# Rework of the prologue: split x-norm statistics and scaling across two engines, earlier gains transpose, re-spread x transposes, PE warm-up matmuls

A Trainium2 kernel in raw Bass, reviewed for correctness before it was run.

## The reference

~~~python
import jax, jax.numpy as jnp
from jax import lax
import numpy as np
D_MODEL = 2048
BATCH = 1
SEQ = 256
DEPTH = 1
PLE_DIM = 256
GDN_HEADS = 8
GDN_DK = 128
GDN_DV = 128
GDN_CONV = 4
GDN_CHUNK = 64
MOBA_HEADS = 8
MOBA_DH = 128
MOBA_BLOCK = 256
MOBA_TOPK = 3
MOBA_Q_BLOCK = 64
D_FF = -(-8 * D_MODEL // (3 * 256)) * 256
RMS_EPS = 1e-6
GDN_QK_W = GDN_HEADS * GDN_DK
GDN_V_W = GDN_HEADS * GDN_DV
MOBA_W = MOBA_HEADS * MOBA_DH
MIX_W = GDN_V_W + MOBA_W
IN_SPLITS = (GDN_QK_W, GDN_QK_W, GDN_V_W, GDN_V_W, GDN_HEADS, GDN_HEADS, MOBA_W, MOBA_W, MOBA_W)
IN_W = sum(IN_SPLITS)
CONV_W = 2 * GDN_QK_W + GDN_V_W
kernel_name = "hybrid_gdn_moba_parallel_heads"
def rms_norm(x, w, eps=RMS_EPS):
    x32 = x.astype(jnp.float32)
    y = x32 * lax.rsqrt(jnp.mean(x32 * x32, axis=-1, keepdims=True) + eps)
    return (y * w.astype(jnp.float32)).astype(x.dtype)
def l2_norm(x, eps=1e-6):
    return x * lax.rsqrt(jnp.sum(x * x, axis=-1, keepdims=True) + eps)
def causal_short_conv(x, w):
    K = w.shape[1]
    T = x.shape[1]
    xp = jnp.pad(x, ((0, 0), (K - 1, 0), (0, 0)))
    out = xp[:, 0:T] * w[:, 0]
    for j in range(1, K):
        out = out + xp[:, j:j + T] * w[:, j]
    return out
def chunk_gated_delta_rule(q, k, v, g, beta):
    B, T, H, Dk = q.shape
    Dv = v.shape[-1]
    C = GDN_CHUNK
    NC = T // C
    to_chunks = lambda t: t.reshape(B, NC, C, H, t.shape[-1]).transpose(0, 3, 1, 2, 4)
    q, k, v = to_chunks(q), to_chunks(k), to_chunks(v)
    g = g.reshape(B, NC, C, H).transpose(0, 3, 1, 2)
    beta = beta.reshape(B, NC, C, H).transpose(0, 3, 1, 2)
    gc = jnp.cumsum(g, axis=-1)
    tril = jnp.tril(jnp.ones((C, C), dtype=bool))
    strict = jnp.tril(jnp.ones((C, C), dtype=bool), -1)
    decay = jnp.exp(jnp.where(tril, gc[..., :, None] - gc[..., None, :], -jnp.inf))
    k_beta = k * beta[..., None]
    v_beta = v * beta[..., None]
    A = jnp.where(strict, jnp.einsum('bhncd,bhnsd->bhncs', k_beta, k) * decay, 0.0)
    eye = jnp.eye(C, dtype=A.dtype)
    Tm = lax.linalg.triangular_solve(eye + A, jnp.broadcast_to(eye, A.shape),
                                     left_side=True, lower=True)
    u = jnp.einsum('bhncs,bhnse->bhnce', Tm, v_beta)
    w = jnp.einsum('bhncs,bhnsd->bhncd', Tm, k_beta * jnp.exp(gc)[..., None])
    qk = jnp.where(tril, jnp.einsum('bhncd,bhnsd->bhncs', q, k) * decay, 0.0)
    g_last = gc[..., -1]
    k_dec = k * jnp.exp(g_last[..., None] - gc)[..., None]
    q_dec = q * jnp.exp(gc)[..., None]
    xs = tuple(jnp.moveaxis(t, 2, 0) for t in (q_dec, k_dec, u, w, qk, g_last))
    def step(S, inp):
        q_c, k_c, u_c, w_c, qk_c, gl = inp
        v_new = u_c - jnp.einsum('bhcd,bhde->bhce', w_c, S)
        o_c = jnp.einsum('bhcd,bhde->bhce', q_c, S) + jnp.einsum('bhcs,bhse->bhce', qk_c, v_new)
        S = S * jnp.exp(gl)[..., None, None] + jnp.einsum('bhcd,bhce->bhde', k_c, v_new)
        return S, o_c
    S0 = jnp.zeros((B, H, Dk, Dv), jnp.float32)
    _, o = lax.scan(step, S0, xs)
    return o.transpose(1, 0, 3, 2, 4).reshape(B, T, H, Dv)
def gated_deltanet(q, k, v, z, b, a, conv_w, A_log, dt_bias, norm_w):
    B, T, _ = q.shape
    dtype = q.dtype
    qkv = jax.nn.silu(causal_short_conv(jnp.concatenate([q, k, v], axis=-1), conv_w))
    q, k, v = jnp.split(qkv, [GDN_QK_W, 2 * GDN_QK_W], axis=-1)
    q = l2_norm(q.reshape(B, T, GDN_HEADS, GDN_DK).astype(jnp.float32)) * (GDN_DK ** -0.5)
    k = l2_norm(k.reshape(B, T, GDN_HEADS, GDN_DK).astype(jnp.float32))
    v = v.reshape(B, T, GDN_HEADS, GDN_DV).astype(jnp.float32)
    beta = jax.nn.sigmoid(b.astype(jnp.float32))
    g = -jnp.exp(A_log.astype(jnp.float32)) * jax.nn.softplus(a.astype(jnp.float32) + dt_bias.astype(jnp.float32))
    o = chunk_gated_delta_rule(q, k, v, g, beta)
    zh = z.reshape(B, T, GDN_HEADS, GDN_DV).astype(jnp.float32)
    o = rms_norm(o, norm_w) * jax.nn.silu(zh)
    return o.reshape(B, T, GDN_V_W).astype(dtype)
def moba_attention(q, k, v, q_gain, k_gain):
    B, T, _ = q.shape
    H, D, BLK, QB = MOBA_HEADS, MOBA_DH, MOBA_BLOCK, MOBA_Q_BLOCK
    heads = lambda t: t.reshape(B, T, H, D)
    q = rms_norm(heads(q), q_gain)
    k = rms_norm(heads(k), k_gain)
    v = heads(v)
    Tp = -(-T // BLK) * BLK
    pad = ((0, 0), (0, Tp - T), (0, 0), (0, 0))
    q, k, v = [jnp.pad(t, pad).transpose(0, 2, 1, 3) for t in (q, k, v)]
    NB = Tp // BLK
    kb = k.reshape(B, H, NB, BLK, D)
    vb = v.reshape(B, H, NB, BLK, D)
    k_mean = jnp.mean(kb.astype(jnp.float32), axis=3)
    q_blk = jnp.arange(Tp) // BLK
    gate = jnp.einsum('bhtd,bhnd->bhtn', q.astype(jnp.float32), k_mean)
    past = jnp.arange(NB)[None, :] < q_blk[:, None]
    gate = jnp.where(past, gate, -jnp.inf)
    n_sel = min(MOBA_TOPK, NB)
    _, sel = lax.top_k(gate, n_sel)
    valid = sel < q_blk[:, None]
    NQ = Tp // QB
    q_s = q.reshape(B, H, NQ, QB, D).transpose(2, 0, 1, 3, 4)
    sel_s = sel.reshape(B, H, NQ, QB, n_sel).transpose(2, 0, 1, 3, 4)
    valid_s = valid.reshape(B, H, NQ, QB, n_sel).transpose(2, 0, 1, 3, 4)
    b_ix = jnp.arange(B)[:, None, None, None]
    h_ix = jnp.arange(H)[None, :, None, None]
    scale = D ** -0.5
    def query_block(args):
        qi, q_c, sel_c, valid_c = args
        q0 = qi * QB
        own = q0 // BLK
        k_own = lax.dynamic_index_in_dim(kb, own, axis=2, keepdims=False)
        v_own = lax.dynamic_index_in_dim(vb, own, axis=2, keepdims=False)
        k_sel = kb[b_ix, h_ix, sel_c]
        v_sel = vb[b_ix, h_ix, sel_c]
        s_sel = jnp.einsum('bhqd,bhqnkd->bhqnk', q_c, k_sel, preferred_element_type=jnp.float32) * scale
        s_sel = jnp.where(valid_c[..., None], s_sel, -jnp.inf).reshape(B, H, QB, n_sel * BLK)
        s_own = jnp.einsum('bhqd,bhkd->bhqk', q_c, k_own, preferred_element_type=jnp.float32) * scale
        causal = (own * BLK + jnp.arange(BLK))[None, :] <= (q0 + jnp.arange(QB))[:, None]
        s_own = jnp.where(causal, s_own, -jnp.inf)
        probs = jax.nn.softmax(jnp.concatenate([s_sel, s_own], axis=-1), axis=-1).astype(v.dtype)
        p_sel = probs[..., :n_sel * BLK].reshape(B, H, QB, n_sel, BLK)
        p_own = probs[..., n_sel * BLK:]
        return (jnp.einsum('bhqnk,bhqnkd->bhqd', p_sel, v_sel)
                + jnp.einsum('bhqk,bhkd->bhqd', p_own, v_own))
    o = lax.map(query_block, (jnp.arange(NQ), q_s, sel_s, valid_s))
    o = o.transpose(1, 0, 3, 2, 4).reshape(B, Tp, H * D)
    return o[:, :T]
def setup_inputs(seed: int = 0) -> dict:
    key = jax.random.key(seed)
    ks = jax.random.split(key, 20)
    f32 = jnp.float32
    nrm = lambda k, shape, s: jax.random.normal(k, shape, f32) * s
    gain = lambda k, shape: 1.0 + 0.02 * jax.random.normal(k, shape, f32)
    dt = jnp.exp(jax.random.uniform(ks[6], (DEPTH, GDN_HEADS), f32, np.log(1e-3), np.log(1e-1)))
    return {
        "x": jax.random.normal(ks[0], (BATCH, SEQ, D_MODEL), f32),
        "p": jax.random.normal(ks[1], (DEPTH, BATCH, SEQ, PLE_DIM), f32),
        "attn_norm": gain(ks[2], (DEPTH, D_MODEL)),
        "w_in": nrm(ks[3], (DEPTH, D_MODEL, IN_W), D_MODEL ** -0.5),
        "conv_w": nrm(ks[4], (DEPTH, CONV_W, GDN_CONV), GDN_CONV ** -0.5),
        "A_log": jnp.log(jax.random.uniform(ks[5], (DEPTH, GDN_HEADS), f32, 1.0, 16.0)),
        "dt_bias": dt + jnp.log(-jnp.expm1(-dt)),
        "gdn_norm": gain(ks[7], (DEPTH, GDN_DV)),
        "q_norm": gain(ks[8], (DEPTH, MOBA_DH)),
        "k_norm": gain(ks[9], (DEPTH, MOBA_DH)),
        "w_o": nrm(ks[10], (DEPTH, MIX_W, D_MODEL), MIX_W ** -0.5),
        "ffn_norm": gain(ks[11], (DEPTH, D_MODEL)),
        "w_gate": nrm(ks[12], (DEPTH, D_MODEL, D_FF), D_MODEL ** -0.5),
        "w_up": nrm(ks[13], (DEPTH, D_MODEL, D_FF), D_MODEL ** -0.5),
        "w_down": nrm(ks[14], (DEPTH, D_FF, D_MODEL), D_FF ** -0.5),
        "ple_norm": gain(ks[15], (DEPTH, D_MODEL)),
        "w_ple_gate": nrm(ks[16], (DEPTH, D_MODEL, D_MODEL), D_MODEL ** -0.5),
        "w_ple_proj": nrm(ks[17], (DEPTH, PLE_DIM, D_MODEL), PLE_DIM ** -0.5),
    }
def reference(x, p, attn_norm, w_in, conv_w, A_log, dt_bias, gdn_norm, q_norm, k_norm,
              w_o, ffn_norm, w_gate, w_up, w_down, ple_norm, w_ple_gate, w_ple_proj):
    h = x
    split_at = list(np.cumsum(IN_SPLITS)[:-1])
    for i in range(DEPTH):
        xn = rms_norm(h, attn_norm[i])
        proj = xn @ w_in[i]
        gq, gk, gv, gz, gb, ga, mq, mk, mv = jnp.split(proj, split_at, axis=-1)
        o_gdn = gated_deltanet(gq, gk, gv, gz, gb, ga, conv_w[i], A_log[i], dt_bias[i], gdn_norm[i])
        o_moba = moba_attention(mq, mk, mv, q_norm[i], k_norm[i])
        h = h + jnp.concatenate([o_gdn, o_moba], axis=-1) @ w_o[i]
        hn = rms_norm(h, ffn_norm[i])
        h = h + (jax.nn.silu(hn @ w_gate[i]) * (hn @ w_up[i])) @ w_down[i]
        gate = jax.nn.sigmoid(rms_norm(h, ple_norm[i]) @ w_ple_gate[i])
        h = h + gate * (p[i] @ w_ple_proj[i])
    return h
_drawn_inputs = setup_inputs
def setup_inputs(seed=0):
    import zlib
    import numpy as np
    out = dict(_drawn_inputs(seed))
    spreads = {}
    factors = {'attn_norm': 4.014,
     'gdn_norm': 7.059,
     'q_norm': 8.0,
     'k_norm': 8.0,
     'ffn_norm': 12.793,
     'ple_norm': 200.0,
     'p': 8.0,
     'w_ple_gate': 8.0,
     'w_ple_proj': 8.0}
    for name, (base, spread) in spreads.items():
        noise = np.random.default_rng([zlib.crc32(name.encode()), seed]).standard_normal(out[name].shape)
        drawn = base * np.exp(spread * noise) if base else spread * noise
        out[name] = __import__('jax').numpy.asarray(drawn.astype(out[name].dtype))
    for name, factor in factors.items():
        out[name] = (out[name] * factor).astype(out[name].dtype)
    return out
~~~

## The kernel before

This version passed the check below.

Parts that the change does not touch are left out, as marked.

~~~python
from contextlib import ExitStack
import concourse.bass as bass
from concourse import mybir
ALU = mybir.AluOpType
ACT = mybir.ActivationFunctionType
AX_X = mybir.AxisListType.X
F32 = mybir.dt.float32
F32R = mybir.dt.float32r
P = 128
TOK = 256
NT = TOK // P
D = 2048
KT = D // P
CB = 512
FF = 5632
HEADS = 8
HG = 4
PLE = 256
CONV = 4
EPS = 1e-6
BANKS = 4
RING = 4
KU = 2
LEAD = 3
CHAN = 3 * HEADS
C_Z, C_BA, C_MOBA = 3 * HEADS * P, 4 * HEADS * P, 4 * HEADS * P + 2 * HEADS
LEVELS = 7
NEG = -1e30
UPB = KT // KU
U_PP, B_PP = 0, 0
U_QKV, B_QKV = U_PP + 4, 4
U_Z, B_Z = U_QKV + 6 * UPB, 10
U_MIX, B_MIX = U_Z + 2 * UPB, 12
U_WO, B_WO = U_MIX + 6 * UPB, 18
FF_A, FF_B = 6, 5
U_GUA, B_GUA = U_WO + 4 * UPB, 22
U_DA, B_DA = U_GUA + FF_A * 2 * UPB, 22 + 2 * FF_A
U_GUB, B_GUB = U_DA + 4 * (FF_A * 4 // KU), B_DA + 4
U_DB, B_DB = U_GUB + FF_B * 2 * UPB, B_GUB + 2 * FF_B
U_PG, B_PG = U_DB + 4 * (FF_B * 4 // KU), B_DB + 4
UNITS = U_PG + 4 * UPB
assert not any(u % RING for u in (U_QKV, U_Z, U_MIX, U_WO, U_GUA, U_DA, U_GUB, U_DB, U_PG))
QKV_BLOCKS = [(kind, half) for half in range(2) for kind in range(3)]
H2 = P // 2
SPLIT_STEPS = {f"{n}{l}" for n in "YZ" for l in range(1, LEVELS - 1)} | {f"TT{LEVELS - 2}"}
LATER = {"o_s": "o", "o_n": "o", "rest": "gcrow", "m_sq": "mT", "m_n": "mT"}
def chunk_steps(b):
    steps = ["q_tok", "k_tok", "gcrow", "v_tok", "rest", "gramQ", "gramA"]
    for l in range(1, LEVELS - 1):
        steps += [f"Y{l}", f"Z{l}"]
    steps += [f"TT{LEVELS - 2}", f"Y{LEVELS - 1}", "ZT"]
    if b % 2:
        steps += ["ks", "u", "qs", "o", "rest", "o_s", "rest", "o_n", "rest", "ogT"]
    else:
        steps += ["u", "S", "o", "rest", "o_s", "rest", "rest", "o_n", "rest", "ogT"]
    return [(s, b) for s in steps]
def plan():
    first = [("p", 0)]
    gates = [("baT", 0), ("ba", 0), ("gc", 0)]
    even, odd = chunk_steps(0) + chunk_steps(2), chunk_steps(1) + chunk_steps(3)
    lag = 2
    pairs = [(odd[i - lag:i - lag + 1] if i >= lag else []) + even[i:i + 1] for i in range(len(odd) + lag)]
    at = {u: [[], []] for u in range(UNITS)}
    at[U_PP][1].append(("gains", 0))
    for g in range(KT // 2):
        at[U_QKV - 1 + g // 4][g // 2 % 2].append(("x", g))
    at[U_QKV + 3][1].append(("taps", 0))
    slots = [U_QKV + n * UPB + j for n in range(3, 6) for j in range(4, UPB)] + list(range(U_Z + 4, U_WO - 4))
    for n, steps in enumerate(pairs):
        at[slots[n * len(slots) // len(pairs)]][1] += steps
    for j in range(4):
        for t in range(NT):
            u = U_MIX + (1 + j) * UPB + 2 + t
            at[u][1].append(("m_sq", 2 * j + t))
            at[u + 2][1].append(("m_n", 2 * j + t))
            at[u + 3 + t][0].append(("mT", 2 * j + t))
    for i, u in enumerate((U_WO - 9, U_WO - 6, U_WO - 3, U_WO)):
        for k in range(2):
            at[u][k].append(("sc", 2 * i + k))
            at[u + 2][k].append(("pT", 2 * i + k))
            at[u + 4][k].append(("pv", 2 * i + k))
# ... lines 82 to 98 left out
def build(nc, A):
    FIRST, AT, BANK_OF = plan()
    with ExitStack() as ctx:
        place = [16512]
        def sb(name, shape, dtype=F32, at=None):
            size = 4
            for n in shape[1:]:
# ... lines 106 to 110 left out
        def sem(name):
            return ctx.enter_context(nc.semaphore(name))
        def bank(name):
            return ctx.enter_context(nc.psum_tensor(name, [P, CB], F32))
# ... lines 115 to 120 left out
        KIB = 1024
# ... lines 122 to 128 left out
        G = [{n: sb(f"{n}{c}", [P, HG, P], at=mix + (40 + 12 * c + 2 * i) * KIB) for i, n in enumerate(names)}
# ... lines 130 to 167 left out
        eye = sb("eye", [P, H2])
        causal = sb("causal", [P, 3 * P])
        NROW = 3 * KT + 3
        rows = sb("rows", [NROW, P])
        gains = sb("gains", [P, NROW + 2])
        G_ATTN, G_FFN, G_PLE, G_GDN, G_Q, G_K = 0, KT, 2 * KT, 3 * KT, 3 * KT + 1, 3 * KT + 2
        G_QS, G_OG = NROW, NROW + 1
        convw = sb("convw", [P, CHAN * CONV])
        a_log = sb("a_log", [P, HEADS])
        dt_b = sb("dt_b", [P, HEADS])
        exp_a = sb("exp_a", [P, HEADS])
        sc = {n: sb(n, [P, NT, HEADS]) for n in ("beta", "dt_in", "dt_abs", "dt_exp", "dt_ln", "dt_sum", "g", "gc", "egc")}
        warm = sb("warm", [P, 1])
        half = sb("half", [P, 2 * HEADS])
        root = sb("root", [P, HG])
        x_ss, x_ms, x_rs = (sb(n, [P, NT]) for n in ("x_ss", "x_ms", "x_rs"))
        x_half = sb("x_half", [P, 2])
        q_ss, q_ms, k_ss, k_ms, k_len, k_inv, k_fac, o_ss, o_ms, o_rs = (
            [sb(f"{n}{c}", [P, HG]) for c in range(2)]
            for n in ("q_ss", "q_ms", "k_ss", "k_ms", "k_len", "k_inv", "k_fac", "o_ss", "o_ms", "o_rs"))
        m_ss, m_ms, m_rs = ([sb(f"{n}{t}", [P, HG]) for t in range(NT)] for n in ("m_ss", "m_ms", "m_rs"))
        nmax, psum_p, rsum = ([sb(f"{n}{i}", [P, 2]) for i in range(2)] for n in ("nmax", "psum_p", "rsum"))
        h_ss = [sb(f"h_ss{i}", [P, NT, 4]) for i in range(2)]
        h_s, h_ms, h_rs = ([sb(f"{n}{i}", [P, NT]) for i in range(2)] for n in ("h_s", "h_ms", "h_rs"))
        pair = [[bank(f"pair{i}{t}") for t in range(2)] for i in range(2)]
        bg = [bank(f"bg{i}") for i in range(BANKS)]
        raw_landed = [sem(f"raw_landed{i}") for i in range(RING)]
        hi_ready, lo_ready, unit_used = sem("hi_ready"), sem("lo_ready"), sem("unit_used")
        pair_free = [sem("pair_free0"), sem("pair_free1")]
        bank_full = [sem(f"bank_full{i}") for i in range(BANKS)]
        bank_free = [sem(f"bank_free{i}") for i in range(BANKS)]
        x_landed, p_landed = [[sem(f"x_landed{t}{q}") for q in range(2)] for t in range(NT)], sem("p_landed")
        x_again = [sem(f"x_again{n}") for n in range(4)]
        small_landed, rows_landed, ba_landed = sem("small_landed"), sem("rows_landed"), sem("ba_landed")
        masks_ready, consts_ready, out_landed = sem("masks_ready"), sem("consts_ready"), sem("out_landed")
        x_sq, x_rstd, x_scaled = [sem("x_sq0"), sem("x_sq1")], sem("x_rstd"), sem("x_scaled")
        x_part, taps_landed = sem("x_part"), sem("taps_landed")
        gain_s, x_hi, p_hi, ba_hi, ba_lo = sem("gain_s"), sem("x_hi"), sem("p_hi"), sem("ba_hi"), sem("ba_lo")
        tap3, taps, conv_sig = sem("tap3"), sem("taps"), sem("conv_sig")
        beta_ready, dt_dve, dt_act, g_ready, egc_ready = (
            sem(n) for n in ("beta_ready", "dt_dve", "dt_act", "g_ready", "egc_ready"))
        q_sum, q_mean, k_sq, k_sum, k_mean, len_ready, fac_ready, ftri_ready = (
            sem(n) for n in ("q_sum", "q_mean", "k_sq", "k_sum", "k_mean", "len_ready", "fac_ready", "ftri_ready"))
        gtri_ready, gap_ready, exp_ready, decay_ready, kd_ready, join_mid, tt0 = (
            sem(n) for n in ("gtri_ready", "gap_ready", "exp_ready", "decay_ready", "kd_ready", "join_mid", "tt0"))
        t_ready = [sem("t_ready0"), sem("t_ready1")]
        r_ready, o_sq, o_sum, o_rstd, o_scaled, og_ready, og_hi_ready = (
            sem(n) for n in ("r_ready", "o_sq", "o_sum", "o_rstd", "o_scaled", "og_ready", "og_hi_ready"))
        z_sig, m_sq, m_sum, m_rstd, mn_ready = (sem(n) for n in ("z_sig", "m_sq", "m_sum", "m_rstd", "mn_ready"))
        max_ready, exp_done, rsum_ready, p_ready, om_hi_ready = (
            sem(n) for n in ("max_ready", "exp_done", "rsum_ready", "p_ready", "om_hi_ready"))
        h_sq, h_sum, h_rstd, h_hi = sem("h_sq"), sem("h_sum"), sem("h_rstd"), sem("h_hi")
# ... lines 220 to 261 left out
        def _(sp):
# ... lines 263 to 266 left out
            def load_x(t):
                for q in range(2):
                    cs = slice(q * (D // 2), (q + 1) * (D // 2))
                    sp.dma_start(h[:, t, cs], x_d[:, t, cs]).then_inc(x_landed[t][q], 16)
            sp.dma_start(p_in[:], A["p"][0, 0].rearrange("(t p) n -> p t n", p=P)).then_inc(p_landed, 16)
            for b in range(4):
# ... lines 273 to 275 left out
            for j in range(6 * UPB):
                kind, half = QKV_BLOCKS[j // UPB]
                load(U_QKV + j, j, w_in, KU * (j % UPB), kind * HEADS * P + half * CB)
                if j == 2:
                    sp.dma_start(tap_rows[:], A["conv_w"][0].rearrange("(m p) j -> m (p j)", p=P)).then_inc(taps_landed, 16)
                    sp.dma_start(a_log[:], A["A_log"].to_broadcast([P, HEADS])).then_inc(small_landed, 16)
                    sp.dma_start(dt_b[:], A["dt_bias"].to_broadcast([P, HEADS])).then_inc(small_landed, 16)
# ... lines 283 to 313 left out
        def _(pool):
            g = nc.gpsimd
            n = 0
            def mask(ins):
                nonlocal n
                n += 1
                ins.then_inc(masks_ready, 1)
                pool.wait_ge(masks_ready, n)
            mask(g.memset(half[:], -0.5))
            mask(g.memset(root[:], 0.5))
            mask(g.memset(ones[:], 1.0))
            mask(g.memset(ident[:], 0.0))
            g.affine_select(out=ident[:], in_=ident[:], compare_op=ALU.not_equal, fill=1.0, base=0,
                            pattern=[[-1, P]], channel_multiplier=1).then_inc(consts_ready, 1)
            def rstd(out, mid, ss, scale, eps, done, count):
                g.tensor_scalar(mid, ss, scale, eps, ALU.mult, ALU.add).then_inc(done, 1)
                pool.wait_ge(done, 2 * count + 1)
                g.tensor_tensor(out, mid, half[:, 0:mid.shape[1]], ALU.pow).then_inc(done, 1)
            for t in range(NT):
                pool.wait_ge(x_sq[t], 1)
                rstd(x_rs[:, t:t + 1], x_ms[:, t:t + 1], x_ss[:, t:t + 1], 1.0 / D, EPS, x_rstd, t)
            mask(g.affine_select(out=triu[:], in_=ones[:], compare_op=ALU.is_ge, fill=0.0, base=0,
                                 pattern=[[1, P]], channel_multiplier=-1))
            mask(g.memset(causal[:], 0.0))
            for o in (0, 2 * P):
                mask(g.affine_select(out=causal[:, o:o + P], in_=causal[:, o:o + P], compare_op=ALU.is_ge, fill=NEG,
                                     base=0, pattern=[[-1, P]], channel_multiplier=1))
            mask(g.memset(join[:], 0.0))
            for l in range(LEVELS):
                b = 1 << l
                m = join[:, l, :].rearrange("p (j two b) -> p j two b", two=2, b=b)[:, :, 0, :]
                o = ones[:].rearrange("p (j two b) -> p j two b", two=2, b=b)[:, :, 0, :]
                mask(g.affine_select(out=m, in_=o, compare_op=ALU.is_ge, fill=0.0, base=-b,
                                     pattern=[[-2 * b, P // (2 * b)], [0, b]], channel_multiplier=1))
                mask(g.affine_select(out=m, in_=m, compare_op=ALU.is_ge, fill=0.0, base=2 * b - 1,
                                     pattern=[[2 * b, P // (2 * b)], [0, b]], channel_multiplier=-1))
# ... lines 350 to 360 left out
            def post(step, b):
                c, hg = b % 2, b // 2
                B = G[c]
                hs = slice(HG * hg, HG * hg + HG)
                if step == "q_tok":
                    pool.wait_ge(q_sum, b + 1)
                    g.tensor_tensor(B["Y"][:], over_heads(triu[:]), over_cols(sc["g"][:, c, hs]),
                                    ALU.mult).then_inc(gtri_ready, 1)
                elif step == "k_tok":
                    pool.wait_ge(k_mean, b + 1)
                    g.tensor_tensor(k_len[c][:], k_ms[c][:], root[:, 0:HG], ALU.pow).then_inc(len_ready, 1)
                    pool.wait_ge(fac_ready, 2 * (b + 1))
                    pool.wait_ge(q_sum, b + 1)
                    g.tensor_tensor(B["T"][:], over_heads(triu[:]), over_cols(k_fac[c][:]),
                                    ALU.mult).then_inc(ftri_ready, 1)
                elif step == "gcrow":
                    pool.wait_ge(exp_ready, b + 1)
                    pool.wait_ge(ftri_ready, b + 1)
                    g.tensor_tensor(B["Y"][:], B["Y"][:], B["T"][:], ALU.mult).then_inc(decay_ready, 1)
                    if not c:
                        wait_read(pool, ("k_tok", b))
                        pool.wait_ge(decay_ready, b + 1)
                        g.tensor_tensor(B["KD"][:], B["KD"][:], B["Y"][:, :, P - 1:P].to_broadcast([P, HG, P]),
                                        ALU.mult).then_inc(kd_ready, 1)
                elif step == "m_sq":
                    pool.wait_ge(m_sum, b + 1)
                    rstd(m_rs[c][:], m_ms[c][:], m_ss[c][:], 1.0 / P, EPS, m_rstd, b)
                elif step == "o_s":
                    pool.wait_ge(o_sum, 2 * (b + 1))
                    g.tensor_tensor(o_rs[c][:], o_ms[c][:], half[:, 0:HG], ALU.pow).then_inc(o_rstd, 1)
            pool.wait_ge(g_ready, 1)
            for u in range(U_QKV, U_WO + 1):
                for k in range(2):
                    for s in AT[u][k]:
                        post(*s)
            for i in range(2):
                pool.wait_ge(h_sum, i + 1)
                rstd(h_rs[i][:], h_ms[i][:], h_s[i][:], 1.0 / D, EPS, h_rstd, i)
        @block.tensor
        def _(pe):
            mm, tp = nc.tensor.matmul, nc.tensor.transpose
            def use(u):
                pe.wait_ge(lo_ready, u + 1)
            def k_tile(j, kk, hi, lo, banks, first, last):
                wh, wl = w_hi[j % RING][:, kk, :], w_lo[j % RING][:, kk, :]
                for t in range(NT):
# ... lines 407 to 416 left out
            def burst(s):
# ... lines 418 to 426 left out
                    pe.wait_ge(bank_free[i], use_n)
                if step in SPLIT_STEPS:
                    bk2, i2, use_2 = where((step + "+", b))
                    if use_2:
                        pe.wait_ge(bank_free[i2], use_2)
                    joined(step, b, (halves(bk[:]), halves(bk2[:])), G[c], c, hg, (bank_full[i], bank_full[i2]))
                    return
                bh = heads(bk[:])
                last = None
                if step == "gains":
                    pe.wait_ge(rows_landed, 16 * 6)
                    pe.wait_ge(consts_ready, 1)
                    last = tp(bk[:, 0:NROW], rows[:], ident[0:NROW, 0:NROW])
                elif step in ("x", "hA", "hB"):
                    if step == "x":
                        if b == 0:
                            pe.wait_ge(x_scaled, NT)
                    elif b % 2 == 0:
                        block = (B_WO if step == "hA" else B_DB) + b // 2
                        wait_pair_read(pe, block)
                    for kk in range(2):
                        for t in range(NT):
                            k = 2 * b + kk
                            last = tp(bk[:, kk * TOK + t * P:kk * TOK + t * P + P], h[:, t, k * P:(k + 1) * P], ident[:])
                elif step == "p":
                    for kk in range(2):
                        for t in range(NT):
                            last = tp(bk[:, kk * TOK + t * P:kk * TOK + t * P + P], p_in[:, t, kk * P:(kk + 1) * P], ident[:])
                elif step == "taps":
                    pe.wait_ge(taps_landed, 16)
                    rows_j = tap_rows[:].rearrange("m (p j) -> m j p", j=CONV)
                    for j in range(CONV):
# ... lines 459 to 557 left out
                        last = mm(o[0:H2, 0:H2], B["y"][H2:P, j, :], B["TT"][H2:P, j, H2:P], start=True, stop=True)
                    elif step == "gcrow":
                        last = mm(o, ones[:], B["Y"][:, j, :], start=True, stop=True)
                    else:
                        l, r = {
                            "gramQ": lambda: (ch[:, HEADS + hd, ts], ch[:, hd, ts]),
                            "gramA": lambda: (ch[:, HEADS + hd, ts], ch[:, HEADS + hd, ts]),
                            "ks": lambda: (ch[:, HEADS + hd, ts], state[:, j, :]),
                            "qs": lambda: (ch[:, hd, ts], state[:, j, :]),
                            "u": lambda: (B["TT"][:, j, :], B["V"][:, j, :]),
                            "S": lambda: (B["KD"][:, j, :], B["T"][:, j, :]),
                            "o": lambda: (ch[:, 2 * HEADS + hd, ts], B["T"][:, j, :]),
                        }[step]()
                        last = mm(o, l, r, start=True, stop=True)
                return last
            for s in FIRST:
                burst(s)
            for b in range(4):
                if b >= 2:
                    wait_pair_read(pe, B_PP + b - 2)
                use(U_PP + b)
                for k in range(KU):
                    last = k_tile(b, k, pT_hi[:, k, :], pT_lo[:, k, :], pair[b % 2], k == 0, k == KU - 1)
                    if k == KU - 1:
                        last.then_inc(unit_used, 1)
                    for s in AT[U_PP + b][k]:
                        burst(s)
            for n in range(6):
                wait_pair_read(pe, B_QKV + n - 2)
                if n == 1:
                    pe.wait_ge(ba_lo, 1)
                    bk, i, use_n = where(("baT", 0))
# ... lines 590 to 613 left out
                if n == 1:
                    ba.then_inc(bank_full[i], 1)
            def straight(u0, b0, blocks, per, hi_lo, behind_3=None):
                for b in range(blocks):
                    pe.wait_ge(pair_free[(b0 + b) % 2], 2 * ((b0 + b) // 2))
# ... lines 619 to 669 left out
            for n, n0, ug, ud, bgt, bd in ((FF_A, 0, U_GUA, U_DA, B_GUA, B_DA), (FF_B, FF_A, U_GUB, U_DB, B_GUB, B_DB)):
# ... lines 671 to 676 left out
                def activations(b, k):
                    if b == 0 and k in (0, 4 * (n - 1)):
                        for q in range(2):
                            pe.wait_ge(ff_free[q], n0 + (n if k else n - 1))
                    return actT_hi[:, k, :], actT_lo[:, k, :]
                straight(ud, bd, 4, n * 4 // KU, activations, turn_last)
# ... lines 683 to 689 left out
        def _(act):
            f = nc.scalar.activation
            act.wait_ge(masks_ready, 1)
            f(warm[:], half[:, 0:1], ACT.Square)
            act.dma_start(rows[0:KT, :], A["attn_norm"][0].rearrange("(k p) -> k p", p=P)).then_inc(rows_landed, 16)
            act.dma_start(rows[KT:2 * KT, :], A["ffn_norm"][0].rearrange("(k p) -> k p", p=P)).then_inc(rows_landed, 16)
            act.dma_start(rows[2 * KT:3 * KT, :], A["ple_norm"][0].rearrange("(k p) -> k p", p=P)).then_inc(rows_landed, 16)
            for i, n in enumerate(("gdn_norm", "q_norm", "k_norm")):
                act.dma_start(rows[3 * KT + i:3 * KT + i + 1, :], A[n]).then_inc(rows_landed, 16)
            def split(u, j):
                act.wait_ge(raw_landed[j % RING], (u - j % RING) * (16 // RING) + 16)
                if not isinstance(u, int) or u >= RING:
                    act.wait_ge(unit_used, u - (RING - 1))
                f(w_hi[j % RING][:], raw[j % RING][:], ACT.Copy).then_inc(hi_ready, 1)
            def post(step, b):
                bk, i, use_n = where((step, b))
# ... lines 706 to 708 left out
                B = G[c]
                hs = slice(HG * hg, HG * hg + HG)
                s = (step, b)
                if step == "gains":
                    wait_full(act, s)
                    f(gains[:, 0:NROW], bk[:, 0:NROW], ACT.Copy).then_inc(gain_s, 1)
                    f(gains[:, G_OG:G_OG + 1], bk[:, G_GDN:G_GDN + 1], ACT.Copy, scale=float(P) ** 0.5).then_inc(gain_s, 1)
                    read_out(s, f(gains[:, G_QS:G_QS + 1], bk[:, G_Q:G_Q + 1], ACT.Copy, scale=float(P) ** -0.5))
                    wait_read(act, s)
                    act.wait_ge(gain_s, 2)
                elif step in ("x", "hA", "hB"):
                    col = {"x": G_ATTN, "hA": G_FFN, "hB": G_PLE}[step]
                    wait_full(act, s)
                    for kk in range(2):
                        k = 2 * b + kk
                        f(xT_hi[:, k, :], bk[:, kk * TOK:(kk + 1) * TOK], ACT.Copy,
                          scale=gains[:, col + k:col + k + 1]).then_inc(x_hi, 1)
                elif step == "p":
                    wait_full(act, s)
                    f(pT_hi[:].rearrange("p k n -> p (k n)"), bk[:], ACT.Copy).then_inc(p_hi, 1)
                elif step == "taps":
                    wait_full(act, s)
# ... lines 731 to 735 left out
                elif step == "ba":
# ... lines 737 to 741 left out
                    act.wait_ge(dt_dve, 2)
                    f(sc["dt_exp"][:], sc["dt_abs"][:], ACT.Exp, scale=-1.0).then_inc(dt_act, 1)
                    act.wait_ge(dt_act, 2)
                    f(sc["dt_ln"][:], sc["dt_exp"][:], ACT.Ln, bias=1.0).then_inc(dt_act, 1)
# ... lines 746 to 751 left out
                elif step == "k_tok":
# ... lines 753 to 755 left out
                    else:
                        f(B["AT"][:], bh, ACT.Square).then_inc(k_sq, 1)
                        read_out(s, f(B["KD"][:], bh, ACT.Copy))
                elif step == "gcrow":
# ... lines 760 to 775 left out
                elif step == "o":
                    wait_read(act, s)
                    f(B["Y"][:], B["V"][:], ACT.Square).then_inc(o_sq, 1)
                elif step == "ogT":
                    wait_full(act, s)
                    f(og_hi[:, hs, ts], bh, ACT.Copy, scale=gains[:, G_OG:G_OG + 1]).then_inc(og_hi_ready, 1)
                elif step == "m_sq":
                    j = b // 2
# ... lines 784 to 786 left out
                    else:
                        act.wait_ge(m_sum, b - 1)
                    f(sq[c][:], pair[(B_MIX + j) % 2][c][:], ACT.Square).then_inc(m_sq, 1)
                elif step == "mT":
                    wait_full(act, s)
# ... lines 792 to 795 left out
                elif step == "sc":
                    act.wait_ge(max_ready, 2 * (b + 1))
                    f(pr[c][:, 0:P], pr[c][:, 0:P], ACT.Exp, bias=nmax[c][:, 0:1],
                      accum_out=psum_p[c][:, 0:1]).then_inc(exp_done, 1)
                    f(pr[c][:, P:3 * P], pr[c][:, P:3 * P], ACT.Exp, bias=nmax[c][:, 1:2],
                      accum_out=psum_p[c][:, 1:2]).then_inc(exp_done, 1)
                elif step == "pT":
                    wait_full(act, s)
                    read_out(s, f(prT[c], bk[:, 0:3 * P], ACT.Copy))
                elif step == "pv":
                    wait_full(act, s)
                    f(om_hi[:, b, :], bk[:, 0:TOK], ACT.Copy).then_inc(om_hi_ready, 1)
            def pp_end(b):
                wait_block(act, U_PP + b)
                f(pp[:, 0, b * CB:(b + 1) * CB], pair[b % 2][0][:], ACT.Copy).then_inc(pair_free[b % 2], 1)
            post("p", 0)
            split(0, 0)
            split(1, 1)
            for q in range(2):
                act.wait_ge(x_landed[0][q], 16)
            f(x_junk[:, :], h[:, 0, :], ACT.Square, accum_out=x_ss[:, 0:1]).then_inc(x_sq[0], 1)
            post("gains", 0)
            split(2, 2)
            pp_end(0)
            act.wait_ge(x_rstd, 2)
            f(h[:, 0, :], h[:, 0, :], ACT.Copy, scale=x_rs[:, 0:1]).then_inc(x_scaled, 1)
            pp_end(1)
            split(3, 3)
            for g in range(2):
                post("x", g)
            pp_end(2)
            split(4, 0)
            for g in range(2, 4):
                post("x", g)
            split(5, 1)
            pp_end(3)
            def conv(n, u):
                kind, half = QKV_BLOCKS[n]
                wait_block(act, U_QKV + n * UPB + UPB - 1)
                if n:
                    wait_pair_read(act, B_QKV + n - 1)
                for m in range(4):
                    t0 = kind * HEADS + 4 * half + m
                    cs = slice(m % 2 * TOK, (m % 2 + 1) * TOK)
                    f(mn[m // 2][:, cs], pair[n % 2][m // 2][:, cs], ACT.Copy,
                      scale=convw[:, t0 * CONV + CONV - 1:t0 * CONV + CONV]).then_inc(tap3, 1)
                split(u, u)
                for q in range(2):
                    act.wait_ge(taps, n * 12 + (10 + 2 * q))
                    f(sq[q][:], mn[q][:], ACT.Sigmoid).then_inc(conv_sig, 1)
            def z_end(b):
                wait_block(act, U_Z + (b + 1) * UPB - 1)
                wait_pair_read(act, B_Z + b - 1)
                for t in range(NT):
                    f(sq[t][:], pair[(B_Z + b) % 2][t][:], ACT.Sigmoid).then_inc(z_sig, 1)
            split(U_QKV + LEAD - 1, LEAD - 1)
            for n in range(6):
                for j in range(UPB):
# ... lines 854 to 859 left out
                    if n == 0 and j == UPB - 1:
                        act.wait_ge(ba_landed, 16)
                        f(wba_hi[:], wba_raw[:], ACT.Copy).then_inc(ba_hi, 1)
                        wait_read(act, ("taps", 0))
                    if n == 2 and j in (1, 5):
# ... lines 865 to 868 left out
            def mix_end(b):
                wait_block(act, U_MIX + b * UPB + UPB - 1)
                n = B_MIX + b
                for t in range(NT):
                    f(mv[:, t, (b - 4) * CB:(b - 3) * CB], pair[n % 2][t][:], ACT.Copy).then_inc(pair_free[n % 2], 1)
            def res_end(last_unit, i, n):
                wait_block(act, last_unit)
                bno = (B_WO if i == 0 else B_DB) + n
                wait_pair_read(act, bno)
                for t in range(NT):
                    f(junk[:], h[:, t, n * CB:(n + 1) * CB], ACT.Square, accum_out=h_ss[i][:, t, n:n + 1]).then_inc(h_sq, 1)
                    act.wait_ge(h_sq, 8 * i + 2 * n + t + 1)
            for u in range(U_Z, U_GUA):
# ... lines 882 to 888 left out
                if u == U_WO + 5:
                    for s in (("pv", HEADS - 2), ("pv", HEADS - 1), ("ogT", 2), ("ogT", 3)):
                        wait_read(act, s)
                    for n in range(4):
                        cs = slice(n * CB, (n + 1) * CB)
                        act.dma_start(h[:, :, cs], x_d[:, :, cs]).then_inc(x_again[n], 16)
                if U_WO - 2 * UPB <= u < U_WO and (u + 1 - U_MIX) % UPB == 0:
                    mix_end((u - U_MIX) // UPB)
                elif U_WO <= u < U_GUA and (u + 1 - U_WO) % UPB == 0:
                    res_end(u, 0, (u - U_WO) // UPB)
            def turned(n, kt):
                for q in range(2):
                    act.wait_ge(ff_full[q], n + 1)
                    act.wait_ge(h_rstd, 2)
                    f(actT_hi[:, bass.ds(kt + 2 * q, 2), :], bg[q][:].rearrange("p (k n) -> p k n", k=2),
                      ACT.Copy).then_inc(act_hi_ready, 1)
            def gate_up(i, u0, b0, n0, peeled):
                for j in range(2 * UPB):
# ... lines 907 to 913 left out
                    if j == UPB - 1:
# ... lines 915 to 917 left out
                        for t in range(NT):
                            f(gate_s[t][:], pair[0][t][:], ACT.Sigmoid, scale=h_rs[0][:, t:t + 1]).then_inc(gate_sig, 1)
            for n, n0, ug, ud, bgt in ((FF_A, 0, U_GUA, U_DA, B_GUA), (FF_B, FF_A, U_GUB, U_DB, B_GUB)):
                gate_up(0, ug, bgt, n0, True)
# ... lines 922 to 955 left out
        def _(dve):
# ... lines 957 to 964 left out
            def post(step, b):
# ... lines 966 to 969 left out
                B = G[c]
# ... lines 971 to 1012 left out
                elif step == "k_tok":
# ... lines 1014 to 1018 left out
                    dve.wait_ge(k_sum, b + 1)
                    v.tensor_scalar(k_ms[c][:], k_ss[c][:], EPS, None, ALU.add).then_inc(k_mean, 1)
                    dve.wait_ge(k_mean, b + 1)
                    v.reciprocal(k_inv[c][:], k_ms[c][:]).then_inc(fac_ready, 1)
# ... lines 1023 to 1028 left out
                elif step == "gcrow":
# ... lines 1030 to 1032 left out
                    wait_read(dve, s)
                    v.tensor_scalar(B["Y"][:], B["Y"][:], 0.0, None, ALU.min).then_inc(gap_ready, 1)
                elif step == "gramQ":
                    wait_full(dve, s)
# ... lines 1037 to 1090 left out
                elif step == "o_s":
# ... lines 1092 to 1094 left out
                    dve.wait_ge(o_sum, 2 * b + 1)
                    v.tensor_tensor(o_ms[c][:], o_ss[c][:], q_ms[c][:], ALU.add).then_inc(o_sum, 1)
                elif step == "o_n":
                    dve.wait_ge(o_rstd, b + 1)
# ... lines 1099 to 1102 left out
                elif step == "m_sq":
                    n = B_MIX + b // 2
                    dve.wait_ge(m_sq, b + 1)
                    if b >= 2:
                        wait_full(dve, ("mT", b - 2))
                    v.tensor_copy(mn[c][:], pair[n % 2][c][:]).then_inc(pair_free[n % 2], 1)
                    v.reduce_sum(m_ss[c][:], heads(sq[c][:]), AX_X).then_inc(m_sum, 1)
                elif step == "m_n":
# ... lines 1111 to 1120 left out
                elif step == "sc":
# ... lines 1122 to 1126 left out
                    for q, (lo, up) in enumerate(((0, P), (P, 3 * P))):
                        v.tensor_reduce(nmax[c][:, q:q + 1], pr[c][:, lo:up], AX_X, ALU.max, negate=True).then_inc(max_ready, 1)
                    dve.wait_ge(exp_done, 2 * (b + 1))
                    v.reciprocal(rsum[c][:], psum_p[c][:]).then_inc(rsum_ready, 1)
                    dve.wait_ge(rsum_ready, b + 1)
                    v.tensor_scalar(pr[c][:, 0:P], pr[c][:, 0:P], rsum[c][:, 0:1], None, ALU.mult)
                    v.tensor_scalar(pr[c][:, P:3 * P], pr[c][:, P:3 * P], rsum[c][:, 1:2], None, ALU.mult).then_inc(p_ready, 1)
                elif step == "pv":
                    dve.wait_ge(om_hi_ready, b + 1)
                    read_out(s, v.tensor_tensor(om_lo[:, b, :], bk[:, 0:TOK], om_hi[:, b, :].bitcast(F32), ALU.subtract))
            def pp_end(b):
                wait_block(dve, U_PP + b)
                v.tensor_copy(pp[:, 1, b * CB:(b + 1) * CB], pair[b % 2][1][:]).then_inc(pair_free[b % 2], 1)
            post("p", 0)
            split(0, 0)
            split(1, 1)
            pp_end(0)
            split(2, 2)
            for q in range(2):
                cs = slice(q * (D // 2), (q + 1) * (D // 2))
                dve.wait_ge(x_landed[1][q], 16)
                v.tensor_tensor_reduce(x_junk2[:, cs], h[:, 1, cs], h[:, 1, cs], 1.0, 0.0, ALU.mult, ALU.add,
                                       x_half[:, q:q + 1]).then_inc(x_part, 1)
            dve.wait_ge(x_part, 2)
            v.tensor_tensor(x_ss[:, 1:2], x_half[:, 0:1], x_half[:, 1:2], ALU.add).then_inc(x_sq[1], 1)
            pp_end(1)
            split(3, 3)
            dve.wait_ge(x_rstd, 4)
            v.tensor_scalar(h[:, 1, :], h[:, 1, :], x_rs[:, 1:2], None, ALU.mult).then_inc(x_scaled, 1)
            for g in range(2):
                post("x", g)
            pp_end(2)
            split(4, 0)
            for g in range(2, 4):
                post("x", g)
            split(5, 1)
            pp_end(3)
            def conv(n, u):
                kind, half = QKV_BLOCKS[n]
                done = 0
                for tap in (2, 1, 0):
                    if tap == 0:
                        split(u, u)
                    sh = CONV - 1 - tap
                    for m in range(4):
                        t0 = kind * HEADS + 4 * half + m
                        if tap == 2:
                            dve.wait_ge(tap3, n * 4 + (m // 2 * 2 + 2))
                        else:
                            dve.wait_ge(taps, n * 12 + (done - 3))
                        o = mn[m // 2][:, m % 2 * TOK + sh:(m % 2 + 1) * TOK]
                        src = pair[n % 2][m // 2][:, m % 2 * TOK:(m % 2 + 1) * TOK - sh]
                        v.scalar_tensor_tensor(out=o, in0=src, scalar=convw[:, t0 * CONV + tap:t0 * CONV + tap + 1], in1=o,
                                               op0=ALU.mult, op1=ALU.add).then_inc(taps, 1)
                        done += 1
                for q in range(2):
# ... lines 1183 to 1207 left out
            def res_end(last_unit, i, n):
# ... lines 1209 to 1212 left out
                for t in range(NT):
                    o = h[:, t, n * CB:(n + 1) * CB]
                    v.tensor_tensor(o, o, pair[bno % 2][t][:], ALU.add).then_inc(pair_free[bno % 2], 1)
                if n == 3:
                    dve.wait_ge(h_sq, 8 * (i + 1))
# ... lines 1218 to 1255 left out
            for n, n0, ug, ud, bgt in ((FF_A, 0, U_GUA, U_DA, B_GUA), (FF_B, FF_A, U_GUB, U_DB, B_GUB)):
# ... lines 1257 to 1260 left out
                if n0 == 0:
                    for j in range(4 * per):
# ... lines 1263 to 1265 left out
                        if (j + 1) % per == 0:
                            b = j // per
                            wait_block(dve, ud + j)
                            for t in range(NT):
                                o = h[:, t, b * CB:(b + 1) * CB]
                                v.tensor_tensor(o, o, pair[b % 2][t][:], ALU.add).then_inc(pair_free[b % 2], 1)
                else:
                    for j in range(4 * per):
# ... lines 1274 to 1296 left out
_INS = ["x", "p", "attn_norm", "w_in", "conv_w", "A_log", "dt_bias", "gdn_norm", "q_norm", "k_norm",
        "w_o", "ffn_norm", "w_gate", "w_up", "w_down", "ple_norm", "w_ple_gate", "w_ple_proj"]
def kernel(**inputs):
# ... lines 1300 to 1305 left out
    for name in _INS:
        a = _np.ascontiguousarray(inputs[name])
        arrays[f"in_{name}_dram"] = a
        args[name] = nc.dram_tensor(f"in_{name}_dram", a.shape, _mybir.dt.from_np(a.dtype), kind="ExternalInput").ap()
    args["out"] = nc.dram_tensor("out_0_dram", (1, TOK, D), _mybir.dt.float32, kind="ExternalOutput").ap()
# ... lines 1311 to 1314 left out
~~~

## The change

The change shortens the start of the kernel. Sums of squares for x are taken per half row on ScalarE and VectorE, already divided by D, so the Pool engine needs one add and one pow per token tile. Scaling is counted per column half, so the first x transposes can start before the whole row is scaled. The gains transpose moves ahead of the first weight unit, the x transposes are spread over units 2 to 6, and dummy matmuls keep the PE busy while it waits.

~~~diff
--- before.py
+++ after.py
@@ -54,17 +54,17 @@
     else:
         steps += ["u", "S", "o", "rest", "o_s", "rest", "rest", "o_n", "rest", "ogT"]
     return [(s, b) for s in steps]
 def plan():
-    first = [("p", 0)]
+    first = [("p", 0), ("gains", 0)]
     gates = [("baT", 0), ("ba", 0), ("gc", 0)]
     even, odd = chunk_steps(0) + chunk_steps(2), chunk_steps(1) + chunk_steps(3)
     lag = 2
     pairs = [(odd[i - lag:i - lag + 1] if i >= lag else []) + even[i:i + 1] for i in range(len(odd) + lag)]
     at = {u: [[], []] for u in range(UNITS)}
-    at[U_PP][1].append(("gains", 0))
     for g in range(KT // 2):
-        at[U_QKV - 1 + g // 4][g // 2 % 2].append(("x", g))
+        u, k = divmod(max(g - 1, 0), 2)
+        at[U_QKV - 1 + u if g > 1 else U_QKV - 2][k if g > 1 else 1].append(("x", g))
     at[U_QKV + 3][1].append(("taps", 0))
     slots = [U_QKV + n * UPB + j for n in range(3, 6) for j in range(4, UPB)] + list(range(U_Z + 4, U_WO - 4))
     for n, steps in enumerate(pairs):
         at[slots[n * len(slots) // len(pairs)]][1] += steps
@@ -179,10 +179,10 @@
         sc = {n: sb(n, [P, NT, HEADS]) for n in ("beta", "dt_in", "dt_abs", "dt_exp", "dt_ln", "dt_sum", "g", "gc", "egc")}
         warm = sb("warm", [P, 1])
         half = sb("half", [P, 2 * HEADS])
         root = sb("root", [P, HG])
-        x_ss, x_ms, x_rs = (sb(n, [P, NT]) for n in ("x_ss", "x_ms", "x_rs"))
-        x_half = sb("x_half", [P, 2])
+        x_ms, x_rs = (sb(n, [P, NT]) for n in ("x_ms", "x_rs"))
+        x_half = [sb(f"x_half{t}", [P, 2]) for t in range(NT)]
         q_ss, q_ms, k_ss, k_ms, k_len, k_inv, k_fac, o_ss, o_ms, o_rs = (
             [sb(f"{n}{c}", [P, HG]) for c in range(2)]
             for n in ("q_ss", "q_ms", "k_ss", "k_ms", "k_len", "k_inv", "k_fac", "o_ss", "o_ms", "o_rs"))
         m_ss, m_ms, m_rs = ([sb(f"{n}{t}", [P, HG]) for t in range(NT)] for n in ("m_ss", "m_ms", "m_rs"))
@@ -199,10 +199,10 @@
         x_landed, p_landed = [[sem(f"x_landed{t}{q}") for q in range(2)] for t in range(NT)], sem("p_landed")
         x_again = [sem(f"x_again{n}") for n in range(4)]
         small_landed, rows_landed, ba_landed = sem("small_landed"), sem("rows_landed"), sem("ba_landed")
         masks_ready, consts_ready, out_landed = sem("masks_ready"), sem("consts_ready"), sem("out_landed")
-        x_sq, x_rstd, x_scaled = [sem("x_sq0"), sem("x_sq1")], sem("x_rstd"), sem("x_scaled")
-        x_part, taps_landed = sem("x_part"), sem("taps_landed")
+        x_sq, x_rstd, x_scaled = [sem("x_sq0"), sem("x_sq1")], sem("x_rstd"), [sem("x_scaled0"), sem("x_scaled1")]
+        taps_landed = sem("taps_landed")
         gain_s, x_hi, p_hi, ba_hi, ba_lo = sem("gain_s"), sem("x_hi"), sem("p_hi"), sem("ba_hi"), sem("ba_lo")
         tap3, taps, conv_sig = sem("tap3"), sem("taps"), sem("conv_sig")
         beta_ready, dt_dve, dt_act, g_ready, egc_ready = (
             sem(n) for n in ("beta_ready", "dt_dve", "dt_act", "g_ready", "egc_ready"))
@@ -329,10 +329,13 @@
                 g.tensor_scalar(mid, ss, scale, eps, ALU.mult, ALU.add).then_inc(done, 1)
                 pool.wait_ge(done, 2 * count + 1)
                 g.tensor_tensor(out, mid, half[:, 0:mid.shape[1]], ALU.pow).then_inc(done, 1)
             for t in range(NT):
-                pool.wait_ge(x_sq[t], 1)
-                rstd(x_rs[:, t:t + 1], x_ms[:, t:t + 1], x_ss[:, t:t + 1], 1.0 / D, EPS, x_rstd, t)
+                pool.wait_ge(x_sq[t], 2)
+                g.tensor_scalar(x_ms[:, t:t + 1], x_half[t][:, 0:1], x_half[t][:, 1:2], EPS, ALU.add,
+                                ALU.add).then_inc(x_rstd, 1)
+                pool.wait_ge(x_rstd, 2 * t + 1)
+                g.tensor_tensor(x_rs[:, t:t + 1], x_ms[:, t:t + 1], half[:, 0:1], ALU.pow).then_inc(x_rstd, 1)
             mask(g.affine_select(out=triu[:], in_=ones[:], compare_op=ALU.is_ge, fill=0.0, base=0,
                                  pattern=[[1, P]], channel_multiplier=-1))
             mask(g.memset(causal[:], 0.0))
             for o in (0, 2 * P):
@@ -438,10 +441,10 @@
                     pe.wait_ge(consts_ready, 1)
                     last = tp(bk[:, 0:NROW], rows[:], ident[0:NROW, 0:NROW])
                 elif step in ("x", "hA", "hB"):
                     if step == "x":
-                        if b == 0:
-                            pe.wait_ge(x_scaled, NT)
+                        if b % 4 == 0:
+                            pe.wait_ge(x_scaled[b // 4], NT)
                     elif b % 2 == 0:
                         block = (B_WO if step == "hA" else B_DB) + b // 2
                         wait_pair_read(pe, block)
                     for kk in range(2):
@@ -569,10 +572,16 @@
                             "o": lambda: (ch[:, 2 * HEADS + hd, ts], B["T"][:, j, :]),
                         }[step]()
                         last = mm(o, l, r, start=True, stop=True)
                 return last
-            for s in FIRST:
-                burst(s)
+            def warm_up(count):
+                for _ in range(count):
+                    mm(pair[1][1][:, 0:P], ones[:], ones[:], start=True, stop=True)
+            pe.wait_ge(masks_ready, 3)
+            warm_up(5)
+            burst(("p", 0))
+            warm_up(6)
+            burst(("gains", 0))
             for b in range(4):
                 if b >= 2:
                     wait_pair_read(pe, B_PP + b - 2)
                 use(U_PP + b)
@@ -810,25 +819,29 @@
                 f(pp[:, 0, b * CB:(b + 1) * CB], pair[b % 2][0][:], ACT.Copy).then_inc(pair_free[b % 2], 1)
             post("p", 0)
             split(0, 0)
             split(1, 1)
-            for q in range(2):
-                act.wait_ge(x_landed[0][q], 16)
-            f(x_junk[:, :], h[:, 0, :], ACT.Square, accum_out=x_ss[:, 0:1]).then_inc(x_sq[0], 1)
             post("gains", 0)
+            def x_square(t, q):
+                act.wait_ge(x_landed[t][q], 16)
+                f(x_junk[:, q * (D // 2):(q + 1) * (D // 2)], h[:, t, q * (D // 2):(q + 1) * (D // 2)], ACT.Square,
+                  scale=float(D) ** -0.5, accum_out=x_half[t][:, q:q + 1]).then_inc(x_sq[t], 1)
+            x_square(0, 0)
             split(2, 2)
             pp_end(0)
-            act.wait_ge(x_rstd, 2)
-            f(h[:, 0, :], h[:, 0, :], ACT.Copy, scale=x_rs[:, 0:1]).then_inc(x_scaled, 1)
+            x_square(1, 0)
+            x_square(1, 1)
+            split(3, 3)
             pp_end(1)
-            split(3, 3)
-            for g in range(2):
-                post("x", g)
+            split(4, 0)
+            post("x", 0)
             pp_end(2)
-            split(4, 0)
+            act.wait_ge(x_rstd, 4)
+            f(h[:, 1, D // 2:D], h[:, 1, D // 2:D], ACT.Copy, scale=x_rs[:, 1:2]).then_inc(x_scaled[1], 1)
+            post("x", 1)
+            split(5, 1)
             for g in range(2, 4):
                 post("x", g)
-            split(5, 1)
             pp_end(3)
             def conv(n, u):
                 kind, half = QKV_BLOCKS[n]
                 wait_block(act, U_QKV + n * UPB + UPB - 1)
@@ -1139,28 +1152,28 @@
                 v.tensor_copy(pp[:, 1, b * CB:(b + 1) * CB], pair[b % 2][1][:]).then_inc(pair_free[b % 2], 1)
             post("p", 0)
             split(0, 0)
             split(1, 1)
+            a, b = slice(0, D // 2), slice(D // 2, D)
+            dve.wait_ge(x_landed[0][1], 16)
+            v.tensor_tensor_reduce(x_junk2[:, b], h[:, 0, b], h[:, 0, b], 1.0 / D, 0.0, ALU.mult, ALU.add,
+                                   x_half[0][:, 1:2]).then_inc(x_sq[0], 1)
             pp_end(0)
             split(2, 2)
-            for q in range(2):
-                cs = slice(q * (D // 2), (q + 1) * (D // 2))
-                dve.wait_ge(x_landed[1][q], 16)
-                v.tensor_tensor_reduce(x_junk2[:, cs], h[:, 1, cs], h[:, 1, cs], 1.0, 0.0, ALU.mult, ALU.add,
-                                       x_half[:, q:q + 1]).then_inc(x_part, 1)
-            dve.wait_ge(x_part, 2)
-            v.tensor_tensor(x_ss[:, 1:2], x_half[:, 0:1], x_half[:, 1:2], ALU.add).then_inc(x_sq[1], 1)
+            dve.wait_ge(x_rstd, 2)
+            v.tensor_scalar(h[:, 0, a], h[:, 0, a], x_rs[:, 0:1], None, ALU.mult).then_inc(x_scaled[0], 1)
+            v.tensor_scalar(h[:, 0, b], h[:, 0, b], x_rs[:, 0:1], None, ALU.mult).then_inc(x_scaled[1], 1)
             pp_end(1)
+            dve.wait_ge(x_rstd, 4)
+            v.tensor_scalar(h[:, 1, a], h[:, 1, a], x_rs[:, 1:2], None, ALU.mult).then_inc(x_scaled[0], 1)
             split(3, 3)
-            dve.wait_ge(x_rstd, 4)
-            v.tensor_scalar(h[:, 1, :], h[:, 1, :], x_rs[:, 1:2], None, ALU.mult).then_inc(x_scaled, 1)
+            split(4, 0)
+            pp_end(2)
             for g in range(2):
                 post("x", g)
-            pp_end(2)
-            split(4, 0)
+            split(5, 1)
             for g in range(2, 4):
                 post("x", g)
-            split(5, 1)
             pp_end(3)
             def conv(n, u):
                 kind, half = QKV_BLOCKS[n]
                 done = 0
~~~

## The check

The check is the build for the chip, then a run in the instruction-level simulator with its race detector on. The run must end, and the outputs must be finite and agree with the reference within bounds. The ways it can end:

A. it passes
B. a data race: two accesses to the same memory (SBUF, PSUM or DRAM) that nothing orders, a PSUM bank conflict among them
C. a semaphore race: a wait that different increments can meet, or an increment or clear that is not ordered with a wait and can change what the wait sees
D. deadlock or hang: instructions wait on each other for ever, whether the build finds the cycle, the simulator stops, or the run times out
E. NaN or inf turns up in an output or on the way
F. wrong values: finite, but they differ from the reference by more than the check allows
G. a read of memory that was never written or still holds another tile's data, or an access out of bounds
H. the build refuses the kernel: no space, an operand or instruction that the hardware rules do not allow, or a check of the builder such as low-precision accumulation
I. the chip stops the program with an error

## The review, before the run

**Same-engine reuse of `x_junk` (ScalarE).** The old code wrote `x_junk[:, :]` once. Now `x_square(0, 0)` writes columns 0:1024, and `x_square(1, 0)` writes the same columns again.
- Between them ACT waits on `raw_landed[2]`, on PE's unit 0 in `pp_end(0)`, and on `x_landed[1][0]`. None of these follows from completion of the first square.
- Its increment goes to `x_sq[0]`, which only Pool waits on. ACT next sees that chain at `act.wait_ge(x_rstd, 4)`, after the second write.
- The same file treats this pattern as needing a wait. `res_end` writes `junk[:]` and follows each write with `act.wait_ge(h_sq, 8 * i + 2 * n + t + 1)`, whose evident purpose on ACT itself is to order the next write to `junk`.

**Placement of the x steps against the posts.** The new formula gives x0, x1 → unit 2 k1; x2 → unit 3 k1; x3 → unit 4 k0; x4 → 4 k1; x5, x6 → unit 5; x7 → 6 k0.
- Before, x0..x3 sat in unit 3 and x4..x7 in unit 4 (`U_QKV`).
- Both prologues still post x0..x3 by hand (`for g in range(2, 4): post("x", g)`). The QKV loops start at unit 4. They are hidden and unchanged, and must have posted x4..x7, almost surely by walking `AT[u]`.
- Unit 4 now holds x3, so ACT and DVE would post it twice.
- On the second pass `wait_full` is already satisfied. ACT rewrites `xT_hi[:, 6:8]` and rereads the bank with nothing ordering it after DVE's first read of the same data.
- By bank rotation x7 probably reuses that bank, so PE could also overwrite it during the repeated read. The Trainium skill's PSUM page counts ACT and DVE on one bank and quadrant as a collision, even when both only read.
- `x_hi` gains two surplus counts, so a DVE wait for x4 could pass before ACT writes it. `bank_free` gets a surplus increment too.

**Checked and found safe**
- `x_sq[0]`: one increment from ACT, one from DVE; Pool waits for 2. `x_sq[1]`: two from ACT.
- `x_rstd`: 1, 2, 3, 4, with waits `2 * t + 1`, 2 and 4.
- `x_scaled[0]`: DVE tile 0 and tile 1, half a. `x_scaled[1]`: DVE tile 0 and ACT tile 1, half b. PE waits for 2 at b = 0 and b = 4; groups 0..3 read columns 0:1024.
- In-place scaling of `h` follows both squares through Pool.
- Warm-up: `masks_ready` 3 means `ones` is written. `pair[1][1]` is touched only by PE until block 1, which presumably restarts accumulation with its first flag.
- Gains: the rows DMAs are issued on ACT before its first post, so the earlier burst cannot block. Bank order stays p, gains, x0, and so on.
- Deadlock walk: x0 needs DVE's tile 1 half a scale, which needs `x_square(1, *)`, which needs `pp_end(0)` and `x_landed[1][q]`. ACT `split(4, 0)` needs unit 0 used. x3 needs unit 4 k0, which needs `pp_end(2)`, the x0 posts and `split(4, 0)`; all precede the x3 post. No cycle.
- Numerics: `scale=float(D) ** -0.5` inside Square and `1.0 / D` in the reduce both give mean terms; EPS is added once.
- The pointer scalar in Pool's `tensor_scalar` is an fp32 [P, 1] operand and looks legal.
- SBUF use is essentially unchanged.

**Least trusted:** the ACT prologue, for the unguarded second write to `x_junk` and for x3 posted by hand while it sits in unit 4. Both show up as unordered accesses before any output is compared.

A 0.11, B 0.78, C 0.04, D 0.03, E 0.01, F 0.01, G 0.01, H 0.01, I 0.00.
Forecast: B.

## The result

The version failed with a data race.

~~~text
RaceCondition: Single-core race (core 0)
WRITE(x_junk_93) without proper synchronization with prior op WRITE(x_junk_93) which is Activation instruction #14, but this WRITE is only synchronized with Activation instructions through #13.
Prior Instruction I-7779 : ACT Activation wait:S[x_landed00]>=16 out=[dt.float32@x_junk_93_set:[[2048, 128], [1, 1024]], dt.float32@x_half0_144_set:[[2, 128], [1, 1]]] in=[dt.float32@h_102_set:[[4096, 128], [1, 1024]], 0, 0.02209708691207961, 0] func=ActivationFunctionType.Square  update:S[x_sq0]++1
Current Instruction I-7785 : ACT Activation wait:S[x_landed10]>=16 out=[dt.float32@x_junk_93_set:[[2048, 128], [1, 1024]], dt.float32@x_half1_145_set:[[2, 128], [1, 1]]] in=[dt.float32@h_102_set+2048:[[4096, 128], [1, 1024]], 0, 0.02209708691207961, 0] func=ActivationFunctionType.Square  update:S[x_sq1]++1
~~~

## The repair

A later version passed the same check. Against the failing version:

~~~diff
--- before.py
+++ after.py
@@ -56,20 +56,19 @@
     return [(s, b) for s in steps]
 def plan():
     first = [("p", 0), ("gains", 0)]
     gates = [("baT", 0), ("ba", 0), ("gc", 0)]
     even, odd = chunk_steps(0) + chunk_steps(2), chunk_steps(1) + chunk_steps(3)
     lag = 2
     pairs = [(odd[i - lag:i - lag + 1] if i >= lag else []) + even[i:i + 1] for i in range(len(odd) + lag)]
     at = {u: [[], []] for u in range(UNITS)}
     for g in range(KT // 2):
-        u, k = divmod(max(g - 1, 0), 2)
-        at[U_QKV - 1 + u if g > 1 else U_QKV - 2][k if g > 1 else 1].append(("x", g))
+        at[U_QKV - 2 + g // 2][g % 2 if g > 1 else 1].append(("x", g))
     at[U_QKV + 3][1].append(("taps", 0))
     slots = [U_QKV + n * UPB + j for n in range(3, 6) for j in range(4, UPB)] + list(range(U_Z + 4, U_WO - 4))
     for n, steps in enumerate(pairs):
         at[slots[n * len(slots) // len(pairs)]][1] += steps
     for j in range(4):
         for t in range(NT):
             u = U_MIX + (1 + j) * UPB + 2 + t
             at[u][1].append(("m_sq", 2 * j + t))
             at[u + 2][1].append(("m_n", 2 * j + t))
@@ -817,20 +816,21 @@
             def pp_end(b):
                 wait_block(act, U_PP + b)
                 f(pp[:, 0, b * CB:(b + 1) * CB], pair[b % 2][0][:], ACT.Copy).then_inc(pair_free[b % 2], 1)
             post("p", 0)
             split(0, 0)
             split(1, 1)
             post("gains", 0)
             def x_square(t, q):
                 act.wait_ge(x_landed[t][q], 16)
-                f(x_junk[:, q * (D // 2):(q + 1) * (D // 2)], h[:, t, q * (D // 2):(q + 1) * (D // 2)], ACT.Square,
-                  scale=float(D) ** -0.5, accum_out=x_half[t][:, q:q + 1]).then_inc(x_sq[t], 1)
+                junk_x = (x_junk, x_junk2)[t - q][:, q * (D // 2):(q + 1) * (D // 2)]
+                f(junk_x, h[:, t, q * (D // 2):(q + 1) * (D // 2)], ACT.Square, scale=float(D) ** -0.5,
+                  accum_out=x_half[t][:, q:q + 1]).then_inc(x_sq[t], 1)
             x_square(0, 0)
             split(2, 2)
             pp_end(0)
             x_square(1, 0)
             x_square(1, 1)
             split(3, 3)
             pp_end(1)
             split(4, 0)
             post("x", 0)
~~~

## Which parts matter

Each of these was run through the same check:

- only the part of the repair at lines 65 to 66 (from `u, k = divmod(max(g - 1, 0), 2)`) of the failing version: failed with a data race, as before
- only the part of the repair at lines 826 to 827 (from `f(x_junk[:, q * (D // 2):(q + 1) * (D // 2)], h[:, t, q * (D // 2):(q `) of the failing version: failed with a data race ("RaceCondition: Single-core race (core 0) / WRITE(xT_hi_49) without proper synchronization with prior op WRITE(xT_hi_49) which is Activation instruction #31, but this WRITE is only synchronized with Activation instructions through #24. / Prior Instruction I-7812 : ACT Activation wait:S[bank_full1]>=2 out=[dt.float32r@xT_hi_49_set+1536:[[4096, 128], [1, 256]]] in=[dt.float32@bg1_set:[[512, 128], [1, 256]], 0, dt.float32@gains_125_set+6:[[53, 128], [1, 1]], 0] func=ActivationFunctionType.Copy  update:S[x_hi]++1")

## Why

Two independent races sit in the change. The tool reports the earlier one.

**First race: `x_junk`.** `x_square` sends its discarded output to `x_junk[:, q * (D // 2):(q + 1) * (D // 2)]`, a range that depends on `q` but not on `t`. So `x_square(0, 0)` and `x_square(1, 0)` both write columns 0:1024.

The message identifies both. The prior instruction waits on `x_landed00` and writes `x_half0_144_set`. The current one waits on `x_landed10`, reads `h_102_set+2048` (tile 1) and writes the same 1024 elements of `x_junk_93_set`.

The instruction numbers fit a count of ACT's code, taking the DMA starts as counted: one `warm`, six `rows` DMAs, `post("p", 0)`, two splits, and three copies in `post("gains", 0)` make 13. `x_square(0, 0)` is #14. The last gains copy, #13, is covered by `wait_read(act, s)`.

After #14 come `split(2, 2)`, which has no `unit_used` wait because 2 < RING, then `pp_end(0)`, then the wait on `x_landed[1][0]`. None of them depends on #14. Its only signal, `x_sq[0]`, goes to Pool, and ACT first meets that chain at the `wait_full` of `post("x", 0)` (Pool's `x_rstd`, VectorE's `x_scaled[0]`, PE's transposes), later in its code than the second write. ACT therefore starts the second write while ordered only through #13.

**Second race: `xT_hi`.** In `plan()`, `divmod(max(g - 1, 0), 2)` for g = 3 is (1, 0), which puts `("x", 3)` at unit 4, slot 0. Both prologues still post x0 to x3 by hand, the last two with `for g in range(2, 4)`. Units from 4 on belong to the loops that start at `U_QKV`.

With only the `x_junk` repair applied, the tool names a prior write at `xT_hi_49_set+1536`, scaled by `gains_125_set+6`. That is k = 6, the first half of x3. Continuing the count above through the prologue, x3's first copy is #31, as the message says. A later write to the same tensor is unordered with it. That write is not printed; the repeated x3 post out of `AT` is the reading that fits. The loop body that would issue it is left out.

**The repair.**
- Lines 826 to 827 select `(x_junk, x_junk2)[t - q]`: (0, 0) gets `x_junk` 0:1024, (1, 0) gets `x_junk2` 0:1024, and (1, 1) gets `x_junk` 1024:2048. VectorE's reduce uses `x_junk2` 1024:2048, so the four outputs are disjoint. No ordering is added; the overlap itself is gone, which is a cure.
- Lines 65 to 66 become `U_QKV - 2 + g // 2`: x0 and x1 in unit 2, x2 and x3 in unit 3, x4 and x5 in unit 4, x6 and x7 in unit 5. The plan again agrees with the four hand-written posts, so x3 is posted once. That too is a cure.

The partial runs show that both parts are needed. The plan part alone fails as before, and the `x_junk` part alone fails on `xT_hi`. The repair has no other lines. The rest of the change (warm-up matmuls, early gains, half-row scaling, the new semaphores) stands unaltered in the version that passes.

The evidence does not settle whether x3's extra `x_hi` and bank counts would have caused a further failure.

## On a chip

The `x_junk` overlap probably does no harm, because no printed line reads that scratch output and the Trainium skill's PSUM page describes the ScalarE queue as strict FIFO. Posting x3 twice could do harm: it reads bank `bg1` again and adds surplus counts, so a later transpose into that bank could be picked up or overwritten too early. This rests on the code and was not run on a chip.

## The review in hindsight

The review was right on the letter and on both places. The deciding step was asking who waits on `x_sq[0]`: "which only Pool waits on. ACT next sees that chain at `act.wait_ge(x_rstd, 4)`, after the second write." It then set that beside `res_end`, where the same file waits on `h_sq` after each write to `junk[:]`. ACT in fact meets the chain a little earlier, through the `wait_full` of `post("x", 0)`, but that too comes after the second write, so the conclusion holds. The tool's message agrees: the second write is ordered only through #13.

Evaluating the new index formula for every g, then comparing it with the hand-written `for g in range(2, 4): post("x", g)`, found the second race. The partial run fits it: the prior write it names is x3's, at k = 6. The review did not say which would be reported first. Code order answers that: the second `x_square` comes before any x post on ACT.

The surplus `x_hi` and `bank_free` counts and the PSUM collision that it listed for x3 remain unconfirmed. The one failing run that got past `x_junk` stopped at the unordered write to `xT_hi`.

## What to carry to other kernels

When one instruction becomes several that share a scratch output, list the exact range each writes, and find the wait on the same engine that covers the earlier write. A signal consumed by another engine orders the later write only if the writing engine has, before that write, waited on something that follows from the signal; here it had not, and the checker objected even though no printed line reads the output. When a schedule table is re-spread, evaluate it for every index and compare it with any hand-unrolled code that assumes where its loop takes over. After explaining one race, keep looking: here each half of the repair alone still failed.
